# A change to a kernel

A Trainium2 kernel in raw Bass. Each change is traced through the code before it is run; then its result is given, and at the end why.

## The inputs

From the reference program:

~~~python
D_MODEL = 1024
BATCH = 1
SEQ = 256
DEPTH = 2
HEAD_DIM = 64
ROPE_THETA = 10000.0
A_HEADS = 8
A_CONFIGS = ((128, 1), (512, 4), (2048, 16))
B_HEADS = 8
B_KV_HEADS = 2
B_WINDOW = 128
C_HEADS = 8
IDX_HEADS = 8
IDX_DIM = 64
TOPK_MAX = 256
QUERY_BLOCK = 128
BAND_BLOCK = 128
D_FF = 2816
LN_EPS = 1e-5
DN_ALPHA = (2 * DEPTH) ** 0.25
DN_BETA = (8 * DEPTH) ** -0.25
A_W = A_HEADS * HEAD_DIM
B_QW = B_HEADS * HEAD_DIM
B_KW = B_KV_HEADS * HEAD_DIM
C_W = C_HEADS * HEAD_DIM
IN_SIZES = (A_W, A_W, A_W,
            B_QW, B_KW, B_KW,
            C_W, HEAD_DIM, HEAD_DIM,
            IDX_HEADS * IDX_DIM, IDX_DIM, IDX_HEADS,
            D_MODEL, D_MODEL, D_MODEL)
D_IN = sum(IN_SIZES)
D_ATTN = D_MODEL // 2
ATTN_HEADS = D_ATTN // HEAD_DIM
Q_BLOCK = 128
D_CONV = D_MODEL // 4
CONV_K = 3
D_POOL = D_MODEL // 4
POOL_WINDOWS = (2, 4, 8, 16)
POOL_GROUPS = len(POOL_WINDOWS)
POOL_GROUP_DIM = D_POOL // POOL_GROUPS
POOL_OUT_DIM = D_MODEL // POOL_GROUPS
def setup_inputs(seed=0):
    out = dict(first_inputs(seed))
    for name, value in second_inputs(seed + 1).items():
        if name != "x":
            out[name + "_2"] = value
    return out
def setup_inputs(seed=0):
    import zlib
    import numpy as np
    out = dict(_drawn_inputs(seed))
    spreads = {}
    factors = {'sink_b': 8.0, 'q_norm_g_2': 8.0, 'k_norm_g_2': 8.0, 'norm_ffn_g_2': 2.988}
    for name, (base, spread) in spreads.items():
        noise = np.random.default_rng([zlib.crc32(name.encode()), seed]).standard_normal(out[name].shape)
        drawn = base * np.exp(spread * noise) if base else spread * noise
        out[name] = __import__('jax').numpy.asarray(drawn.astype(out[name].dtype))
    for name, factor in factors.items():
        out[name] = (out[name] * factor).astype(out[name].dtype)
    return out
~~~

## The kernel

This version passes the check below. Parts that the changes do not touch are left out, as marked.

~~~python
from contextlib import ExitStack
import numpy as np
import concourse.bass as bass
from concourse import mybir
F32 = mybir.dt.float32
F32R = mybir.dt.float32r
I32 = mybir.dt.int32
ALU = mybir.AluOpType
ACT = mybir.ActivationFunctionType
AX = mybir.AxisListType.X
P = 128
SEQ, DM, LAYERS = 256, 1024, 2
TT = SEQ // P
KT = DM // P
HD = 64
HEADS = 8
DFF = 2816
PANEL = 512
FJ = DFF // 256
RING = 3
CH = 2048
# ... lines 22 to 24 left out
LAG = 16
# ... lines 26 to 32 left out
CHUNKS = {"ffn": 3 * FJ, "mix1": 36, "mix2": 30}
BASE = [sum(CHUNKS[kind] for kind in PHASES[:ph]) for ph in range(len(PHASES) + 1)]
G = [base // RING for base in BASE]
FFNS = [ph for ph, kind in enumerate(PHASES) if kind == "ffn"]
# ... lines 37 to 41 left out
def two_pi_parts():
    rest, parts = 2 * np.pi, []
    for _ in range(4):
        step = 2.0 ** (np.floor(np.log2(rest)) - 7)
        part = np.floor(rest / step) * step
# ... lines 47 to 49 left out
def shape_constants():
# ... lines 51 to 59 left out
    inv = 10000.0 ** (-np.arange(0, HD, 2) / HD)
    wide = np.concatenate(
        [np.eye(P), np.broadcast_to(np.concatenate([inv, inv]), (P, HD)), mask_a, mask_b, causal, up_to], 1)
    pool = np.zeros((P, 2, SEQ))
    for ch in range(2):
        for half in range(2):
            w = (2, 4, 8, 16)[2 * ch + half]
            pool[64 * half:64 * half + 64, ch] = 1.0 / np.minimum(np.arange(SEQ) + 1.0, w)
    return {"c_wide": wide.astype(np.float32), "c_pool": pool.astype(np.float32)}
def build_program(nc, d, out):
    with ExitStack() as ctx:
        def sem(name):
            return ctx.enter_context(nc.semaphore(name))
        def sb(name, shape, dt=F32, scope=ctx):
# ... lines 74 to 88 stand in the diff
        mask_a, mask_b, causal, up_to = (wide[:, P + HD + i * SEQ:P + HD + (i + 1) * SEQ] for i in range(4))
        cos = sb("cos", [P, TT, HD])
        sin = sb("sin", [P, TT, HD])
        stats = sb("stats", [P, TT, 2, 6])
        mean_var = sb("mean_var", [P, TT, 2])
        var_eps = sb("var_eps", [P, TT, 16])
        rstd = sb("rstd", [P, TT, 16])
        sum_sq = sb("sum_sq", [P, TT, 2])
        qk_var = sb("qk_var", [P, 2, TT, HEADS])
        qk_rstd = sb("qk_rstd", [P, 2, TT, HEADS])
        minus_half = sb("minus_half", [P, 16])
        with ExitStack() as ff:
# ... lines 101 to 110 stand in the diff
            turns = sb("turns", [P, TT, HD], scope=ff)
            hn = sb("hn", [P, TT, DM], scope=ff)
            mix_gain = sb("mix_gain", [P, DM], scope=ff)
        with ExitStack() as mx:
            q_raw = sb("q_raw", [P, TT, PANEL], scope=mx)
            rope_out = sb("rope_out", [P, TT, PANEL], scope=mx)
            S_sb = sb("S_sb", [P, 6, PANEL], scope=mx)
            merged = S_sb[:, 0:4, :].rearrange("p (t n) c -> p t (n c)", t=TT)
            misc = sb("misc", [P, TT, MISC_W], scope=mx)
            gates = sb("gates", [P, TT, 3 * DM], scope=mx)
            qi_T = sb("qi_T", [P, 4, SEQ], scope=mx)
            qc_T = sb("qc_T", [P, 4, SEQ], scope=mx)
            kx_T = sb("kx_T", [P, 4, SEQ], scope=mx)
            va = sb("va", [P, TT, 512], scope=mx)
            pT = sb("pT", [P, CH], scope=mx)
            bias_c = sb("bias_c", [P, TT, SEQ], scope=mx)
            max8 = sb("max8", [P, TT, 8], scope=mx)
            nmax = sb("nmax", [P, TT, 3, HEADS], scope=mx)
            rsum = sb("rsum", [P, TT, 3, HEADS], scope=mx)
            rinv = sb("rinv", [P, TT, HEADS], scope=mx)
            sink = sb("sink", [P, HEADS], scope=mx)
# ... lines 132 to 160 stand in the diff
        u_pad = misc[:].rearrange("p t c -> p (t c)")[:, 0:2 * (LAG + SEQ)].rearrange("p (c s) -> p c s", c=2)
        kx_flat = kx_T[:].rearrange("p a b -> p (a b)")
        run_a = kx_flat[:, 0:2 * (LAG + SEQ)].rearrange("p (c s) -> p c s", c=2)
        neg_cT = kx_flat[:, 2 * (LAG + SEQ):2 * (LAG + SEQ) + SEQ]
        window_d = bias_c
        logf_wide = pT[:, 0:2 * P].rearrange("p (t c) -> p t c", t=TT)
        relu = pT[:, 0:1024].rearrange("p (b c) -> p b c", b=2)
        qa_T = qi_T
        addend = [tmp[:], pT[:, 0:PANEL]]
        o_tile = [S_sb[:, 0, :], S_sb[:, 1, :]]
# ... lines 171 to 178 left out
        raw_loaded = [sem(f"raw_loaded{i}") for i in range(RING)]
        misc_loaded = [sem(f"misc_loaded{i}") for i in range(2)]
        hi_done = sem("hi_done")
        lo_done = sem("lo_done")
        chunk_used = sem("chunk_used")
        x_ready = sem("x_ready")
        xT_psum = sem("xT_psum")
        xT_hi_done = sem("xT_hi_done")
        xT_lo_done = sem("xT_lo_done")
# ... lines 188 to 193 stand in the diff
        hT_lo_done = sem("hT_lo_done")
        acc_ready = sem("acc_ready")
        ln_step = [sem(f"ln_step{tok}") for tok in range(TT)]
        var_ready = sem("var_ready")
        rstd_ready = sem("rstd_ready")
        gb_loaded = sem("gb_loaded")
        stored = sem("stored")
        sink_loaded = sem("sink_loaded")
        rope_step = sem("rope_step")
# ... lines 203 to 231 left out
        class Mixer:
            def __init__(self, tag, jobs, order, total, last_chunk, ready_no, first_gate, first_branch):
                self.ticket = {job: k for k, job in enumerate(jobs)}
# ... lines 235 to 257 left out
        def chunk_no(g, i):
            return g * RING + (i + 1)
        def slot(ph, i):
            return EXTRA if i == 0 else (BASE[ph] + i - ph - 1) % RING
        def wait_slot(act, ph, g, i):
            if i == 0:
                if ph:
                    act.wait_ge(chunk_used, chunk_no(G[ph - 1], 0) + RING)
            elif i < 4:
                act.wait_ge(chunk_used, chunk_no(g, i) - 1)
            else:
                act.wait_ge(chunk_used, chunk_no(g, i))
        def sp_chunk(sp, g, i, pieces):
            sp.wait_ge(lo_done, chunk_no(g, i))
# ... lines 272 to 277 left out
        def act_split(act, ph, g, i, n=CH):
            act.wait_ge(raw_loaded[i % RING], loaded(g, i))
            wait_slot(act, ph, g, i)
            act.activation(cut(w_hi, slot(ph, i), n), cut(w_raw, i % RING, n), ACT.Copy).then_inc(hi_done, 1)
# ... lines 282 to 286 left out
        def dve_split(dve, ph, g, i, n=CH):
            dve.wait_ge(hi_done, chunk_no(g, i))
            dve.tensor_tensor(cut(w_lo, slot(ph, i), n), cut(w_raw, i % RING, n), cut(w_hi, slot(ph, i), n).bitcast(F32),
                              ALU.subtract).then_inc(lo_done, 1)
        def three(pe, dst, hi, lo, whi, wlo, start, stop):
            pe.matmul(dst, hi, whi, start=start, stop=False, skip_group_check=True)
            pe.matmul(dst, hi, wlo, start=False, stop=False, skip_group_check=True)
            return pe.matmul(dst, lo, whi, start=False, stop=stop, skip_group_check=True)
        def pe_part(pe, at, dst, tok, k0, nk, first, last, hiT, loT, n=PANEL, col=0, pitch=PANEL):
# ... lines 296 to 302 left out
        def pe_transposes(pe, ph, buf, ready, base, tok):
            for half in range(2):
# ... lines 305 to 307 left out
                for q in range(4):
                    kt = 4 * half + q
                    mm = pe.transpose(T[half][:, q * P:(q + 1) * P], buf[:, tok, kt * P:(kt + 1) * P], ident)
                mm.then_inc(xT_psum, 1)
        def pe_first_panel(pe, ph, g, banks, ready, src, n=PANEL):
            for tok in range(TT):
                pe_transposes(pe, ph, *src, tok)
                for h in range(2):
                    pe.wait_ge(lo_done, chunk_no(g, h) + RING)
                    pe.wait_ge(xT_lo_done, ph * 4 + (2 * tok + h + 1))
                    mm = pe_part(pe, slot(ph, h), banks[tok], tok, 4 * h, 4, h == 0, h == 1, xT_hi, xT_lo, n)
                    if tok == 1:
                        mm.then_inc(chunk_used, 1)
                    elif h == 1:
                        mm.then_inc(ready, 1)
        def act_xT(act, ph, tok):
            for half in range(2):
                act.wait_ge(xT_psum, ph * 4 + (2 * tok + half + 1))
                act.activation(xT_hi[:, 4 * half:4 * half + 4, tok * P:(tok + 1) * P],
                               T[half].rearrange("p (k c) -> p k c", k=4), ACT.Copy).then_inc(xT_hi_done, 1)
        def dve_xT(dve, ph, tok, halves=(0, 1)):
            for half in halves:
                dve.wait_ge(xT_hi_done, ph * 4 + (2 * tok + half + 1))
                o = (slice(None), slice(4 * half, 4 * half + 4), slice(tok * P, (tok + 1) * P))
                dve.tensor_tensor(xT_lo[o], T[half].rearrange("p (k c) -> p k c", k=4),
                                  xT_hi[o].bitcast(F32), ALU.subtract).then_inc(xT_lo_done, 1)
        def sp_ffn(sp, ph, w_in, w_out, after_first=None):
            g = G[ph]
            def load_in(gg, i, k, h):
                v = w_raw[:, i % RING, :].rearrange("p (t s c) -> p t s c", t=4, s=2)
                sp_chunk(sp, gg, i, [(v[:, :, s, :], w_in[h, :, :, s, bass.ds(k * 256, 256)]) for s in range(2)])
            def load_out(gg, i, k):
                v = w_raw[:, i % RING, :].rearrange("p (t c) -> p t c", t=2)
                sp_chunk(sp, gg, i, [(v[:, t, :], w_out[bass.ds(k * 256 + t * P, P), :]) for t in range(2)])
            load_in(g, 0, 0, 0)
            if after_first is not None:
# ... lines 344 to 346 left out
            load_in(g, 3, 1, 1)
            load_out(g, 4, 0)
            if ph < PH2:
                sp_gain_bias(sp, ph, d["ln_g"][ph // 3, ph % 3, :], d["ln_b"][ph // 3, ph % 3, :])
            if ph < LAST and PHASES[ph + 1] == "mix2":
                sp.wait_ge(x_ready, ph * 4 + 4)
                sp.dma_start(mix_gain[:], d["norm_mix_g_2"][(ph + 1 - PH2) // 2].partition_broadcast(P)).then_inc(gain_loaded, 16)
            with sp.Fori(1, FJ - 1) as j:
                load_in(g + j, 2, j + 1, 0)
# ... lines 356 to 382 stand in the diff
            pe_first_panel(pe, ph, g, O[0:2], gu_ready, src)
            def h_transposes():
# ... lines 385 to 417 stand in the diff
                for tok in range(TT):
                    if tok == 0:
                        act.wait_ge(gu_ready, f * FJ + 1)
                    else:
# ... lines 422 to 499 stand in the diff
        def banks_of(ph):
            return FFN_BANKS if PHASES[ph] == "ffn" else MIX_BANKS
        def wait_bank(dve, ph, tok, n):
            ends = BASE[ph + 1] + RING
            if tok == 0:
                dve.wait_ge(acc_ready, ACC_BEFORE[ph] + n + 1)
            elif n == 1:
                dve.wait_ge(chunk_used, ends)
            elif PHASES[ph] == "ffn":
                dve.wait_ge(acc_ready, ACC_BEFORE[ph] + 3)
            else:
                dve.wait_ge(chunk_used, ends - 1)
        def ln_sum(dve, ph, tok, n):
            wait_bank(dve, ph, tok, n)
            xs = x[:, tok, n * PANEL:(n + 1) * PANEL]
            dve.scalar_tensor_tensor(xs, xs, DN_ALPHA, banks_of(ph)[tok][n][:, :], ALU.mult,
                                     ALU.add).then_inc(ln_step[tok], 1)
            dve.wait_ge(ln_step[tok], ph * LN_STEPS + 2 * n + 1)
            dve.bn_stats(stats[:, tok, n, :], xs).then_inc(ln_step[tok], 1)
        def ln_variance(dve, ph, tok):
# ... lines 520 to 522 left out
            dve.tensor_scalar(var_eps[:, tok, 0:1], mean_var[:, tok, 1:2], LN_EPS, None, ALU.add).then_inc(var_ready, 1)
        def ln_apply(dve, ph, tok, rstd_no):
            dve.wait_ge(gb_loaded, ph * 32 + 32)
            dve.wait_ge(rstd_ready, rstd_no)
            for n in range(2):
                c = slice(n * PANEL, (n + 1) * PANEL)
                dve.scalar_tensor_tensor(x[:, tok, c], x[:, tok, c], mean_var[:, tok, 0:1], gb[:, 0, c],
                                         ALU.subtract, ALU.mult).then_inc(ln_step[tok], 1)
                dve.wait_ge(ln_step[tok], ph * LN_STEPS + 6 + n)
                dve.scalar_tensor_tensor(x[:, tok, c], x[:, tok, c], rstd[:, tok, 0:1], gb[:, 1, c],
                                         ALU.mult, ALU.add).then_inc(x_ready, 1)
        def pool_rstd(pool, no, tok):
            pool.wait_ge(var_ready, no)
# ... lines 536 to 540 left out
        SMALL = [O[2], O[3], T[0], T[1]]
# ... lines 542 to 579 left out
        for at in ((11, 0), (11, 1), (12, 0), (13, 0), (13, 1), (14, 0), (15, 0), (16, 0)):
# ... lines 581 to 583 left out
        def sp_mix1(sp, ph, l):
# ... lines 585 to 587 left out
            for h in range(2):
                sp.wait_ge(lo_done, chunk_no(g, h))
# ... lines 590 to 612 left out
        def pe_common(pe, M, ph, l, ml):
# ... lines 614 to 623 left out
            def panel(i, n=PANEL):
                for h in range(2):
                    pe.wait_ge(lo_done, chunk_no(g, 2 * i + h) + RING)
# ... lines 627 to 632 left out
                    mm.then_inc(chunk_used, 1)
# ... lines 634 to 664 left out
            def branch(i, n, half):
                ch = M.last_chunk(i)
                pe.wait_ge(lo_done, chunk_no(g, ch) + RING)
# ... lines 668 to 674 left out
                mm.then_inc(chunk_used, 1)
# ... lines 676 to 683 left out
            def out_product(n, chunk):
                par = (M.total + n) % 2
                pe.wait_ge(lo_done, chunk_no(g, chunk) + RING)
# ... lines 687 to 689 left out
                mm.then_inc(chunk_used, 1)
            def out_product_end(chunk):
                for tok in range(TT):
                    for n in range(2):
                        if tok == 0:
                            pe.wait_ge(lo_done, chunk_no(g, chunk + n) + RING)
                        mm = pe_part(pe, slot(ph, chunk + n), m_banks(M.total + n)[tok], tok, 4, 4, False, True, xT_hi, xT_lo)
                        mm.then_inc(chunk_used if tok == 1 else acc_ready, 1)
# ... lines 698 to 769 left out
        def act_common(act, M, ph, l):
# ... lines 771 to 775 left out
            def panel_wait(i, tok):
                if (i, tok) in M.ready_no:
                    act.wait_ge(M.panel_ready, l * M.panels + M.ready_no[i, tok])
                else:
                    act.wait_ge(chunk_used, chunk_no(g, M.last_chunk(i)) + RING)
# ... lines 781 to 798 left out
            def p_transposed(n):
                for u, (tile, heads) in enumerate(UNITS):
                    b, src = ready(("pT", n, u))
                    c = u % 4 * PANEL
                    act.activation(pT[:, c:c + PANEL], src[:, :], ACT.Copy).then_inc(M.w_free[b], 1)
            def o_split(n):
                for tok in range(TT):
                    b, src = ready(("oT", n, tok))
                    act.activation(oT_hi[n][:, :, tok * P:(tok + 1) * P], src.rearrange("p (k c) -> p k c", k=4),
                                   ACT.Copy).then_inc(M.split_hi, 1)
            def gate(i):
                for tok in range(TT):
                    panel_wait(i, tok)
                    c = (i - M.first_gate) * PANEL
                    act.activation(gates[:, tok, c:c + PANEL], m_banks(i)[tok][:, :], ACT.Tanh,
                                   scale=0.5).then_inc(M.m_free[i % 2][tok], 1)
            def merged_hi(half):
                for tok in range(TT):
                    b, src = ready(("mT", half, tok))
                    act.activation(xT_hi[:, 4 * half:4 * half + 4, tok * P:(tok + 1) * P],
                                   src.rearrange("p (k c) -> p k c", k=4), ACT.Copy, scale=0.5).then_inc(M.split_hi, 1)
            return ready, panel_wait, splits, exps, p_transposed, o_split, gate, merged_hi
        def act_mix1(act, ph, l):
            g = G[ph]
            M = M1
            ready, panel_wait, splits, exps, p_transposed, o_split, gate, merged_hi = act_common(act, M, ph, l)
            def to_q_raw(r):
                for tok in range(TT):
# ... lines 827 to 829 left out
                    act.activation(q_raw[:, tok, :], m_banks(r)[tok][:, :], ACT.Copy).then_inc(M.m_free[r % 2][tok], 1)
            for tok in range(TT):
                panel_wait(0, tok)
                act.activation(misc[:, tok, :], A[tok][:, 0:MISC_W], ACT.Copy).then_inc(M.m_free[0][tok], 1)
# ... lines 834 to 848 left out
            exps("B")
            splits(7)
            for tok in range(TT):
                panel_wait(6, tok)
                act.activation(va[:, tok, :], A[tok][:, :], ACT.Copy).then_inc(M.m_free[0][tok], 1)
# ... lines 854 to 857 left out
            exps("C")
# ... lines 859 to 864 left out
            exps("A")
# ... lines 866 to 880 left out
        def pool_sums(pool, M, l, ml, panels):
            s = 0
            for i, half in panels:
                for tok in range(TT):
# ... lines 885 to 888 left out
                    pool.tensor_tensor(m, m, addend[tok], ALU.add).then_inc(merge_step, 1)
                    s += 1
        def pool_mix1(pool, l):
            M = M1
            n = 0
            for r in range(ROPES):
                for tok in range(TT):
# ... lines 896 to 911 left out
                    pool.tensor_tensor(outs[-1], src, c, ALU.mult).then_inc(rope_step, 1)
                    if r or tok:
                        pool.wait_ge(rope_done, l * (ROPES * TT) + (r * TT + tok))
                    pool.tensor_tensor(t[:, :, 0:32], src[:, :, 32:64], s0, ALU.mult).then_inc(rope_step, 1)
                    pool.tensor_tensor(t[:, :, 32:64], src[:, :, 0:32], s1, ALU.mult).then_inc(rope_step, 1)
                    n += 3
                    pool.wait_ge(rope_step, l * ROPE_STEPS + n)
                    for o in outs[:-1]:
                        pool.tensor_tensor(o, outs[-1], t, ALU.add).then_inc(rope_step, 1)
# ... lines 921 to 923 left out
                    pool.tensor_tensor(outs[-1], outs[-1], t, ALU.add).then_inc(rope_done, 1)
# ... lines 925 to 929 left out
        def dve_common(dve, M, ph, l, ml):
# ... lines 931 to 938 left out
            def panel_wait(i, tok):
                if (i, tok) in M.ready_no:
                    dve.wait_ge(M.panel_ready, l * M.panels + M.ready_no[i, tok])
                else:
                    dve.wait_ge(chunk_used, chunk_no(g, M.last_chunk(i)) + RING)
            def normalise(n):
                i = M.order.index(n)
                for tile in range(TT):
                    dve.wait_ge(M.exp_done, l * M.attn + (i * 6 + (2 if tile == 0 else 6)))
                    r = rsum[:, tile, i, :]
                    if n == "B":
                        dve.wait_ge(sink_exp, l * 2 + (tile + 1))
                        dve.tensor_tensor(r, r, sinkm[:, tile, :], ALU.add).then_inc(M.rinv_step, 1)
                        dve.wait_ge(M.rinv_step, l * M.recips + (2 * tile + 1))
                    dve.reciprocal(rinv[:, tile, :], r).then_inc(M.rinv_step, 1)
                    k = 2 * tile + 2 if n == "B" else 2 * ("B" in M.order) + 2 * i + tile + 1
                    dve.wait_ge(M.rinv_step, l * M.recips + k)
                    b, src = ready(("pv", n, tile))
                    dve.tensor_tensor(o_tile[tile].rearrange("p (h e) -> p h e", e=HD),
                                      src.rearrange("p (h e) -> p h e", e=HD),
                                      rinv[:, tile, :].unsqueeze(2).broadcast_to([P, HEADS, HD]),
                                      ALU.mult).then_inc(M.w_free[b], 1)
            def o_split(n):
                for tok in range(TT):
# ... lines 963 to 965 left out
                    dve.tensor_tensor(oT_lo[n][o], src.rearrange("p (k c) -> p k c", k=4),
                                      oT_hi[n][o].bitcast(F32), ALU.subtract).then_inc(M.w_free[b], 1)
            def merge(i, gate, half, sums):
                for tok in range(TT):
# ... lines 970 to 974 left out
                    dve.scalar_tensor_tensor(m if sums is None else addend[tok], gates[:, tok, c:c + PANEL], 1.0,
                                             m_banks(i)[tok][:, :], ALU.add, ALU.mult).then_inc(M.m_free[i % 2][tok], 1)
            def merged_lo(half):
                for tok in range(TT):
# ... lines 979 to 981 left out
                    dve.scalar_tensor_tensor(xT_lo[o], src.rearrange("p (k c) -> p k c", k=4), 0.5,
                                             xT_hi[o].bitcast(F32), ALU.mult, ALU.subtract).then_inc(M.w_free[b], 1)
            return ready, splits, panel_wait, normalise, o_split, merge, merged_lo
        def dve_mix1(dve, ph, l):
# ... lines 986 to 994 left out
            step = [0]
# ... lines 996 to 998 left out
            def stepped_wait():
                dve.wait_ge(acc_step, l * ACC_STEPS + step[0])
# ... lines 1001 to 1032 left out
            def logits(n):
# ... lines 1034 to 1036 left out
                for u, (tile, heads) in enumerate(UNITS):
# ... lines 1038 to 1040 left out
                         "C": bias_c[:, tile, 0:keys]}[n]
                    s = S_sb[:, u, :].rearrange("p (h k) -> p h k", k=keys)
                    dve.scalar_tensor_tensor(s, src.rearrange("p (h k) -> p h k", k=keys), SCALE,
                                             m.unsqueeze(1).broadcast_to([P, len(heads), keys]),
                                             ALU.mult, ALU.add).then_inc(M.w_free[b], 1)
# ... lines 1046 to 1048 left out
                    if n == "B":
# ... lines 1050 to 1055 left out
                        if u in (1, 5):
                            dve.wait_ge(M.smax, l * M.attn + (u + 1))
                            dve.tensor_tensor(sinkm[:, tile, :], nmax[:, tile, i, :], sink[:],
                                              ALU.add).then_inc(smax_step, 1)
# ... lines 1060 to 1105 left out
        def dve_head(dve, ph, tok, gain, rstd_no):
            dve.wait_ge(row_sq[tok], (ph - PH2) * 2 + 2)
            dve.scalar_tensor_tensor(var_eps[:, tok, 0:1], sum_sq[:, tok, 0:1], RMS_EPS, sum_sq[:, tok, 1:2], ALU.add,
                                     ALU.add).then_inc(var_ready, 1)
# ... lines 1110 to 1112 left out
            for n in range(2):
                c = slice(n * PANEL, (n + 1) * PANEL)
                dve.scalar_tensor_tensor(hn[:, tok, c], x[:, tok, c], rstd[:, tok, 0:1], gain[:, c],
                                         ALU.mult, ALU.mult).then_inc(hn_ready, 1)
        def dve_tail(dve, ph, tok, n):
            wait_bank(dve, ph, tok, n)
            xs = x[:, tok, n * PANEL:(n + 1) * PANEL]
            dve.tensor_tensor(xs, xs, banks_of(ph)[tok][n][:, :], ALU.add).then_inc(x_ready, 1)
        def sp_mix2(sp, ph, l):
# ... lines 1122 to 1131 left out
            sp.dma_start(wf_raw[:], forget_columns).then_inc(small_loaded, 16)
            sp.dma_start(forget[:, 0, 0, :], d["forget_b_2"][l].partition_broadcast(P)).then_inc(small_loaded, 16)
            sp.dma_start(qk_gain[:, 0, :], d["k_norm_g_2"][l].partition_broadcast(P)).then_inc(small_loaded, 16)
            sp.dma_start(qk_gain[:, 1, :], d["q_norm_g_2"][l].partition_broadcast(P)).then_inc(small_loaded, 16)
            with nc.allow_non_contiguous_dma(reason="a channel's taps, one channel per partition"):
                for c in range(2):
                    taps = d["conv_w_2"][l].rearrange("j (c p) -> c p j", p=P)[c]
                    sp.dma_start(conv_taps[:, c, :], taps).then_inc(small_loaded, 16)
            sp.dma_start(inv_count[:], d["c_pool"]).then_inc(small_loaded, 16)
# ... lines 1141 to 1159 left out
        def pe_mix2(pe, ph, l):
# ... lines 1161 to 1183 left out
            def running_sums():
# ... lines 1185 to 1192 left out
                pe.matmul(dst[:, P:SEQ], logf_wide[:, 1, :], up_to[:, 0:P], start=False, stop=True,
                          skip_group_check=True).then_inc(M.w_ready[b], 1)
            def channel_panel(i):
                for h in range(2):
                    pe.wait_ge(lo_done, chunk_no(g, 2 * i + h) + RING)
# ... lines 1198 to 1208 left out
                    mm.then_inc(chunk_used, 1)
            def pool_product():
                pe.wait_ge(lo_done, chunk_no(g, POOL_CHUNK) + RING)
                pe.wait_ge(pool_lo_done, l + 1)
                for i in (11, 12):
                    half = slice(64 * (i - 11), 64 * (i - 11) + 64)
                    for tok in range(TT):
# ... lines 1216 to 1222 left out
                        mm.then_inc(*((M.panel_ready, 1) if i == 11 or tok == 0 else (chunk_used, 1)))
            def conv_product():
                pe.wait_ge(lo_done, chunk_no(g, CONV_CHUNK) + RING)
                pe.wait_ge(conv_lo_done, l + 1)
                for i in (13, 14):
                    for tok in range(TT):
# ... lines 1229 to 1231 left out
                        mm.then_inc(*((M.panel_ready, 1) if i == 13 or tok == 0 else (chunk_used, 1)))
# ... lines 1233 to 1275 left out
        def act_mix2(act, ph, l):
            g = G[ph]
            M = M2
            ready, panel_wait, splits, exps, p_transposed, o_split, gate, merged_hi = act_common(act, M, ph, l)
# ... lines 1280 to 1287 left out
            act.activation(wf[:, :, 0:HEADS], wf_raw[:], ACT.Copy).then_inc(wf_hi_done, 1)
# ... lines 1289 to 1735 left out
~~~

## The check

Each version is built for the chip and then run in the instruction-level simulator with its race detector on. The run must end, and the outputs must be finite and agree with the reference within bounds. A version can fail by a data race, a semaphore race, a deadlock, NaN or inf, wrong values, a read of memory that it has not written, or a refusal by the build. The simulator fills memory that was never written with NaN and refuses most reads of bytes that still belong to an earlier tile.

## Change 1, to the kernel above

~~~diff
--- before.py
+++ after.py
@@ -74,15 +74,44 @@
             return scope.enter_context(nc.sbuf_tensor(name, shape, dt))
         def bank(name):
             return ctx.enter_context(nc.psum_tensor(name, [P, PANEL], F32))
-        A = [bank("bankA0"), bank("bankA1")]
+        gate_banks = ctx.enter_context(nc.psum_tensor("bankG", [P, 2, PANEL], F32))
+        up_banks = ctx.enter_context(nc.psum_tensor("bankU", [P, 2, PANEL], F32))
         O = [bank(f"bankO{i}") for i in range(4)]
-        T = [bank("bankT0"), bank("bankT1")]
-        w_raw = sb("w_raw", [P, RING, CH])
+        A = [gate_banks[:, 0, :], up_banks[:, 0, :]]
+        T = [gate_banks[:, 1, :], up_banks[:, 1, :]]
         w_hi = sb("w_hi", [P, RING + 1, CH], F32R)
         w_lo = sb("w_lo", [P, RING + 1, CH], F32R)
+        xT = sb("xT", [P, KT, 2, SEQ], F32R)
+        xT_hi, xT_lo = xT[:, :, 0, :], xT[:, :, 1, :]
+        with ExitStack() as down:
+            hT_hi = sb("hT_hi", [P, 2, SEQ], F32R, scope=down)
+            hT_lo = sb("hT_lo", [P, 2, SEQ], F32R, scope=down)
+            last_hi = sb("last_hi", [P, 2, SEQ], F32R, scope=down)
+            last_lo = sb("last_lo", [P, 2, SEQ], F32R, scope=down)
+        oT_hi = {"B": sb("oT_hiB", [P, 4, SEQ], F32R)}
+        oT_lo = {"B": sb("oT_loB", [P, 4, SEQ], F32R)}
+        with ExitStack() as channels:
+            conv_hi = sb("conv_hi", [P, 2, SEQ], F32R, scope=channels)
+            conv_lo = sb("conv_lo", [P, 2, SEQ], F32R, scope=channels)
+            pool_hi = sb("pool_hi", [P, 2, SEQ], F32R, scope=channels)
+            pool_lo = sb("pool_lo", [P, 2, SEQ], F32R, scope=channels)
+            z_pad = sb("z_pad", [P, 2, 2 + SEQ], scope=channels)
+            run_b = sb("run_b", [P, 2, LAG + SEQ], scope=channels)
+            inv_count = sb("inv_count", [P, 2, SEQ], scope=channels)
+            conv_taps = sb("conv_taps", [P, 2, 3], scope=channels)
+            wf_raw = sb("wf_raw", [P, KT, HEADS], scope=channels)
+            wf = sb("wf", [P, KT, 2 * HEADS], F32R, scope=channels)
+            qk_gain = sb("qk_gain", [P, 2, HD], scope=channels)
+            forget = sb("forget", [P, 4, TT, HEADS], scope=channels)
+        oT_hi["C"] = sb("oT_hiC", [P, 4, SEQ], F32R)
+        oT_lo["C"] = sb("oT_loC", [P, 4, SEQ], F32R)
+        with ExitStack() as early:
+            ka_T = sb("ka_T", [P, 4, SEQ], scope=early)
+            rope_tmp = sb("rope_tmp", [P, PANEL], scope=early)
+        oT_hi["A"] = sb("oT_hiA", [P, 4, SEQ], F32R)
+        oT_lo["A"] = sb("oT_loA", [P, 4, SEQ], F32R)
+        w_raw = sb("w_raw", [P, RING, CH])
         x = sb("x", [P, TT, DM])
-        xT_hi = sb("xT_hi", [P, KT, SEQ], F32R)
-        xT_lo = sb("xT_lo", [P, KT, SEQ], F32R)
         wide = sb("wide", [P, 128 + 4 * SEQ + HD])
         ident = wide[:, 0:P]
         inv_freq = wide[:, P:P + HD]
@@ -101,10 +130,8 @@
             gb = sb("gb", [P, 2, DM], scope=ff)
             h_sb = sb("h_sb", [P, 512], scope=ff)
             th_sb = sb("th_sb", [P, 512], scope=ff)
-            hT_hi = sb("hT_hi", [P, 2, SEQ], F32R, scope=ff)
-            hT_lo = sb("hT_lo", [P, 2, SEQ], F32R, scope=ff)
-            last_hi = sb("last_hi", [P, 2, SEQ], F32R, scope=ff)
-            last_lo = sb("last_lo", [P, 2, SEQ], F32R, scope=ff)
+            g_sb = sb("g_sb", [P, 2, SEQ], scope=ff)
+            u_sb = sb("u_sb", [P, 2, SEQ], scope=ff)
             pos_i = sb("pos_i", [P, TT], I32, scope=ff)
             pos_f = sb("pos_f", [P, TT], scope=ff)
             ang = sb("ang", [P, TT, HD], scope=ff)
@@ -132,29 +159,6 @@
             sinkm = sb("sinkm", [P, TT, HEADS], scope=mx)
             tmp = sb("tmp", [P, PANEL], scope=mx)
             qb_T = sb("qb_T", [P, 4, SEQ], scope=mx)
-            oT_hi = {"B": sb("oT_hiB", [P, 4, SEQ], F32R, scope=mx)}
-            oT_lo = {"B": sb("oT_loB", [P, 4, SEQ], F32R, scope=mx)}
-            with ExitStack() as m1:
-                oT_hi["C"] = sb("oT_hiC", [P, 4, SEQ], F32R, scope=m1)
-                oT_lo["C"] = sb("oT_loC", [P, 4, SEQ], F32R, scope=m1)
-                with ExitStack() as early:
-                    ka_T = sb("ka_T", [P, 4, SEQ], scope=early)
-                    rope_tmp = sb("rope_tmp", [P, PANEL], scope=early)
-                oT_hi["A"] = sb("oT_hiA", [P, 4, SEQ], F32R, scope=m1)
-                oT_lo["A"] = sb("oT_loA", [P, 4, SEQ], F32R, scope=m1)
-            with ExitStack() as m2:
-                conv_hi = sb("conv_hi", [P, 2, SEQ], F32R, scope=m2)
-                conv_lo = sb("conv_lo", [P, 2, SEQ], F32R, scope=m2)
-                pool_hi = sb("pool_hi", [P, 2, SEQ], F32R, scope=m2)
-                pool_lo = sb("pool_lo", [P, 2, SEQ], F32R, scope=m2)
-                z_pad = sb("z_pad", [P, 2, 2 + SEQ], scope=m2)
-                run_b = sb("run_b", [P, 2, LAG + SEQ], scope=m2)
-                inv_count = sb("inv_count", [P, 2, SEQ], scope=m2)
-                conv_taps = sb("conv_taps", [P, 2, 3], scope=m2)
-                wf_raw = sb("wf_raw", [P, KT, HEADS], scope=m2)
-                wf = sb("wf", [P, KT, 2 * HEADS], F32R, scope=m2)
-                qk_gain = sb("qk_gain", [P, 2, HD], scope=m2)
-                forget = sb("forget", [P, 4, TT, HEADS], scope=m2)
         q2_T, k2_T = qi_T, qc_T
         oT_hi["D"], oT_lo["D"] = oT_hi["B"], oT_lo["B"]
         cx_sb, cb_sb = qb_T[:, 0:2, :], qb_T[:, 2:4, :]
@@ -188,6 +192,10 @@
         gu_ready = sem("gu_ready")
         th_ready = sem("th_ready")
         t1_done = sem("t1_done")
+        gl_copied = sem("gl_copied")
+        gate_summed = sem("gate_summed")
+        ul_copied = sem("ul_copied")
+        up_summed = sem("up_summed")
         h_ready = sem("h_ready")
         hT_psum = sem("hT_psum")
         hT_hi_done = sem("hT_hi_done")
@@ -356,27 +364,35 @@
                 load_in(g + j, 3, j + 1, 1)
                 load_out(g + j, 4, j)
             load_out(g, 32, FJ - 1)
-        H_STEPS = FJ + 1
+        GATE_STEPS, UP_STEPS = FJ - 1, FJ
+        TH_STEPS, H_STEPS, HT_STEPS = FJ + 1, FJ + 2, FJ + 1
         def pe_ffn(pe, ph, src):
             g, f = G[ph], FFNS.index(ph)
-            def down(i, tok, first, last, hi, lo, done=None):
-                for n in range(2):
+            def down(i, tok, columns, first, last, hi, lo, done=None):
+                for n in columns:
                     mm = pe_part(pe, slot(ph, i), O[2 * tok + n], tok, 0, 2, first, last, hi, lo, col=n * PANEL, pitch=DM)
                     if done is not None:
                         mm.then_inc(done[n], 1)
                 return mm
-            def gate_up(gg, i, between=None):
+            def gate_up(gg, i, k, between=None):
                 for h in range(2):
                     if h == 1 and between:
                         between()
                     pe.wait_ge(lo_done, chunk_no(gg, i + h) + RING)
-                    for s in range(2):
+                    for s, banks in enumerate((gate_banks, up_banks)):
+                        if h == 0:
+                            if s == 0:
+                                pe.wait_ge(gate_summed, f * GATE_STEPS + (k - 1))
+                            else:
+                                pe.wait_ge(up_summed, f * UP_STEPS + (k - 1))
                         for q in range(2):
                             for t in range(4):
                                 c = t * PANEL + s * 256 + q * P
-                                mm = three(pe, A[s][:, q * SEQ:(q + 1) * SEQ], w_hi[:, slot(ph, i + h), c:c + P],
-                                           w_lo[:, slot(ph, i + h), c:c + P], xT_hi[:, 4 * h + t, :],
-                                           xT_lo[:, 4 * h + t, :], h == 0 and q == 0 and t == 0, h == 1 and t == 3)
+                                at, kt = slot(ph, i + h), 4 * h + t
+                                pe.matmul(banks[:, q, :], w_hi[:, at, c:c + P], xT[:, kt, :, :].rearrange("p u c -> p (u c)"),
+                                          start=h == 0 and t == 0, stop=h == 1 and t == 3, skip_group_check=True)
+                                mm = pe.matmul(banks[:, q, 0:SEQ], w_lo[:, at, c:c + P], xT_hi[:, kt, :], start=False,
+                                               stop=h == 1 and t == 3, skip_group_check=True)
                         if h == 1 and s == 0:
                             mm.then_inc(gu_ready, 1)
                     mm.then_inc(chunk_used, 1)
@@ -385,33 +401,34 @@
                 for tok in range(TT):
                     pe.wait_ge(h_ready, f * H_STEPS + (tok + 1))
                     for t in range(2):
-                        mm = pe.transpose(T[0][:, (2 * t + tok) * P:(2 * t + tok + 1) * P],
+                        mm = pe.transpose(O[2][:, (2 * t + tok) * P:(2 * t + tok + 1) * P],
                                           h_sb[:, tok * 256 + t * P:tok * 256 + (t + 1) * P], ident)
                 mm.then_inc(hT_psum, 1)
-            gate_up(g, 2, between=h_transposes)
-            pe.wait_ge(hT_lo_done, f * FJ + 1)
+            both = range(2)
+            gate_up(g, 2, 1, between=h_transposes)
+            pe.wait_ge(hT_lo_done, f * HT_STEPS + 1)
             pe.wait_ge(lo_done, chunk_no(g, 4) + RING)
             for tok in range(TT):
-                mm = down(4, tok, True, False, hT_hi, hT_lo)
+                mm = down(4, tok, both, True, False, hT_hi, hT_lo)
             mm.then_inc(chunk_used, 1)
             with pe.Fori(1, FJ - 2) as j:
-                pe.wait_ge(h_ready, f * H_STEPS + (j + 2))
-                gate_up(g + j, 2)
-                pe.wait_ge(hT_lo_done, f * FJ + (j + 1))
+                gate_up(g + j, 2, j + 1)
+                pe.wait_ge(hT_lo_done, f * HT_STEPS + (j + 1))
                 pe.wait_ge(lo_done, chunk_no(g + j, 4) + RING)
                 for tok in range(TT):
-                    mm = down(4, tok, False, False, hT_hi, hT_lo)
+                    mm = down(4, tok, both, False, False, hT_hi, hT_lo)
                 mm.then_inc(chunk_used, 1)
-            pe.wait_ge(h_ready, f * H_STEPS + FJ)
-            gate_up(g, 29)
-            pe.wait_ge(hT_lo_done, f * FJ + (FJ - 1))
+            gate_up(g, 29, FJ - 1)
+            pe.wait_ge(hT_lo_done, f * HT_STEPS + (FJ - 1))
             pe.wait_ge(lo_done, chunk_no(g, 31) + RING)
-            down(31, 0, False, False, hT_hi, hT_lo)
-            pe.wait_ge(hT_lo_done, f * FJ + FJ)
+            down(31, 0, both, False, False, hT_hi, hT_lo)
+            down(31, 1, (0,), False, False, hT_hi, hT_lo)
+            pe.wait_ge(hT_lo_done, f * HT_STEPS + FJ)
             pe.wait_ge(lo_done, chunk_no(g, 32) + RING)
-            down(32, 0, False, True, last_hi, last_lo, (acc_ready, acc_ready))
-            down(31, 1, False, False, hT_hi, hT_lo).then_inc(chunk_used, 1)
-            down(32, 1, False, True, last_hi, last_lo, (acc_ready, chunk_used))
+            down(32, 0, both, False, True, last_hi, last_lo, (acc_ready, acc_ready))
+            down(31, 1, (1,), False, False, hT_hi, hT_lo).then_inc(chunk_used, 1)
+            pe.wait_ge(hT_lo_done, f * HT_STEPS + (FJ + 1))
+            down(32, 1, both, False, True, last_hi, last_lo, (acc_ready, chunk_used))
         def act_ffn(act, ph, prefetch, before_last=None):
             g, f = G[ph], FFNS.index(ph)
             def first_tanh():
@@ -422,78 +439,117 @@
                         act.wait_ge(chunk_used, chunk_no(g, 1) + RING)
                     act.activation(th_sb[:, tok * 256:(tok + 1) * 256], O[tok][:, 0:256], ACT.Tanh,
                                    scale=0.5).then_inc(th_ready, 1)
+            def gate_low(k):
+                act.wait_ge(gu_ready, f * FJ + (k + 1))
+                act.wait_ge(t1_done, f * TH_STEPS + (k + 1))
+                act.activation(g_sb[:], gate_banks[:, :, SEQ:], ACT.Copy).then_inc(gl_copied, 1)
             def tanh(k):
+                act.wait_ge(gate_summed, f * GATE_STEPS + k)
                 act.wait_ge(h_ready, f * H_STEPS + (k + 1))
-                act.wait_ge(gu_ready, f * FJ + (k + 1))
-                act.activation(th_sb[:], A[0][:, :], ACT.Tanh, scale=0.5).then_inc(th_ready, 1)
-            def hT(k, dst, gg=None):
+                act.activation(th_sb[:].rearrange("p (t c) -> p t c", t=2), g_sb[:], ACT.Tanh,
+                               scale=0.5).then_inc(th_ready, 1)
+            def up_low(k, used):
+                act.wait_ge(chunk_used, used)
+                act.wait_ge(h_ready, f * H_STEPS + (k + 1))
+                act.activation(u_sb[:], up_banks[:, :, SEQ:], ACT.Copy).then_inc(ul_copied, 1)
+            def hT(k, gg):
                 act.wait_ge(h_ready, f * H_STEPS + (k + 2))
-                if gg is not None:
-                    act.wait_ge(chunk_used, chunk_no(gg, 1) + RING)
-                act.activation(dst[:], h_sb[:].rearrange("p (t c) -> p t c", t=2), ACT.Copy).then_inc(hT_hi_done, 1)
+                act.wait_ge(chunk_used, chunk_no(gg, 1) + RING)
+                act.activation(hT_hi[:], h_sb[:].rearrange("p (t c) -> p t c", t=2), ACT.Copy).then_inc(hT_hi_done, 1)
             first_tanh()
             act_split(act, ph, g, 4)
             act.wait_ge(hT_psum, f + 1)
-            act.activation(hT_hi[:], T[0].rearrange("p (k c) -> p k c", k=2), ACT.Copy).then_inc(hT_hi_done, 1)
+            act.activation(hT_hi[:], O[2].rearrange("p (k c) -> p k c", k=2), ACT.Copy).then_inc(hT_hi_done, 1)
             act_split(act, ph, g, 5)
+            gate_low(1)
             tanh(1)
+            up_low(1, chunk_no(g, 3) + RING)
             act_split(act, ph, g, 6)
-            hT(1, hT_hi, g + 1)
+            hT(1, g + 1)
             with act.Fori(1, FJ - 2) as j:
                 act_split(act, ph, g + j, 4)
                 act_split(act, ph, g + j, 5)
+                gate_low(j + 1)
                 tanh(j + 1)
+                up_low(j + 1, chunk_no(g + j, 3) + RING)
                 act_split(act, ph, g + j, 6)
-                hT(j + 1, hT_hi, g + (j + 1))
+                hT(j + 1, g + (j + 1))
             act_split(act, ph, g, 31)
             act_split(act, ph, g, 32)
             prefetch(0)
             if before_last is not None:
                 before_last()
+            gate_low(FJ - 1)
             tanh(FJ - 1)
-            hT(FJ - 1, last_hi)
+            up_low(FJ - 1, chunk_no(g, 30) + RING)
+            for tok in range(TT):
+                act.wait_ge(h_ready, f * H_STEPS + (FJ + 1 + tok))
+                c = slice(tok * P, (tok + 1) * P)
+                act.activation(last_hi[:, :, c], h_sb[:].rearrange("p (t c) -> p t c", t=2)[:, :, c],
+                               ACT.Copy).then_inc(hT_hi_done, 1)
             prefetch(1)
         def dve_ffn(dve, ph, h_scale, prefetch, before_last=None):
             g, f = G[ph], FFNS.index(ph)
-            def swiglu(n, th, gate, up, h, wait_up=None):
+            def first_swiglu(tok):
+                n = f * TH_STEPS + (tok + 1)
+                c = slice(tok * 256, (tok + 1) * 256)
+                th = th_sb[:, c]
                 dve.wait_ge(th_ready, n)
-                dve.scalar_tensor_tensor(th, th, 1.0, gate, ALU.add, ALU.mult).then_inc(t1_done, 1)
+                dve.scalar_tensor_tensor(th, th, 1.0, O[tok][:, 0:256], ALU.add, ALU.mult).then_inc(t1_done, 1)
                 dve.wait_ge(t1_done, n)
-                if wait_up is not None:
-                    dve.wait_ge(chunk_used, wait_up)
-                dve.scalar_tensor_tensor(h, th, h_scale, up, ALU.mult, ALU.mult).then_inc(h_ready, 1)
-            def step(k, gg, i):
-                swiglu(f * H_STEPS + (k + 2), th_sb[:], A[0][:, :], A[1][:, :], h_sb[:], chunk_no(gg, i) + RING)
-            def hT(k, hi, lo):
-                dve.wait_ge(hT_hi_done, f * FJ + (k + 1))
-                dve.tensor_tensor(lo[:], h_sb[:].rearrange("p (t c) -> p t c", t=2), hi[:].bitcast(F32),
+                dve.scalar_tensor_tensor(h_sb[:, c], th, h_scale, O[tok][:, 256:512], ALU.mult, ALU.mult).then_inc(h_ready, 1)
+            def gate(k):
+                dve.wait_ge(gl_copied, f * GATE_STEPS + k)
+                dve.tensor_tensor(g_sb[:], gate_banks[:, :, 0:SEQ], g_sb[:], ALU.add).then_inc(gate_summed, 1)
+                dve.wait_ge(th_ready, f * TH_STEPS + (k + 2))
+                th = th_sb[:].rearrange("p (t c) -> p t c", t=2)
+                dve.scalar_tensor_tensor(th, th, 1.0, g_sb[:], ALU.add, ALU.mult).then_inc(t1_done, 1)
+            def up(k, no, cols=slice(0, SEQ)):
+                dve.wait_ge(ul_copied, f * GATE_STEPS + k)
+                u = u_sb[:, :, cols]
+                dve.tensor_tensor(u, up_banks[:, :, 0:SEQ][:, :, cols], u, ALU.add).then_inc(up_summed, 1)
+                dve.wait_ge(up_summed, f * UP_STEPS + no)
+                dve.wait_ge(t1_done, f * TH_STEPS + (k + 2))
+                dve.scalar_tensor_tensor(h_sb[:].rearrange("p (t c) -> p t c", t=2)[:, :, cols],
+                                         th_sb[:].rearrange("p (t c) -> p t c", t=2)[:, :, cols], h_scale, u,
+                                         ALU.mult, ALU.mult).then_inc(h_ready, 1)
+            def hT(k):
+                dve.wait_ge(hT_hi_done, f * HT_STEPS + (k + 1))
+                dve.tensor_tensor(hT_lo[:], h_sb[:].rearrange("p (t c) -> p t c", t=2), hT_hi[:].bitcast(F32),
                                   ALU.subtract).then_inc(hT_lo_done, 1)
             dve_split(dve, ph, g, 2)
             dve_split(dve, ph, g, 3)
             for tok in range(TT):
-                c = slice(tok * 256, (tok + 1) * 256)
-                swiglu(f * H_STEPS + (tok + 1), th_sb[:, c], O[tok][:, 0:256], O[tok][:, 256:512], h_sb[:, c])
+                first_swiglu(tok)
             dve_split(dve, ph, g, 4)
-            dve.wait_ge(hT_hi_done, f * FJ + 1)
-            dve.tensor_tensor(hT_lo[:], T[0].rearrange("p (k c) -> p k c", k=2), hT_hi[:].bitcast(F32),
+            dve.wait_ge(hT_hi_done, f * HT_STEPS + 1)
+            dve.tensor_tensor(hT_lo[:], O[2].rearrange("p (k c) -> p k c", k=2), hT_hi[:].bitcast(F32),
                               ALU.subtract).then_inc(hT_lo_done, 1)
             dve_split(dve, ph, g, 5)
-            step(1, g, 3)
+            gate(1)
+            up(1, 1)
             dve_split(dve, ph, g, 6)
-            hT(1, hT_hi, hT_lo)
+            hT(1)
             with dve.Fori(1, FJ - 2) as j:
                 dve_split(dve, ph, g + j, 4)
                 dve_split(dve, ph, g + j, 5)
-                step(j + 1, g + j, 3)
+                gate(j + 1)
+                up(j + 1, j + 1)
                 dve_split(dve, ph, g + j, 6)
-                hT(j + 1, hT_hi, hT_lo)
+                hT(j + 1)
             dve_split(dve, ph, g, 31)
             dve_split(dve, ph, g, 32)
             prefetch(0)
             if before_last is not None:
                 before_last()
-            step(FJ - 1, g, 30)
-            hT(FJ - 1, last_hi, last_lo)
+            gate(FJ - 1)
+            for tok in range(TT):
+                up(FJ - 1, FJ - 1 + tok, slice(tok * P, (tok + 1) * P))
+            for tok in range(TT):
+                c = slice(tok * P, (tok + 1) * P)
+                dve.wait_ge(hT_hi_done, f * HT_STEPS + (FJ + tok))
+                dve.tensor_tensor(last_lo[:, :, c], h_sb[:].rearrange("p (t c) -> p t c", t=2)[:, :, c],
+                                  last_hi[:, :, c].bitcast(F32), ALU.subtract).then_inc(hT_lo_done, 1)
             prefetch(1)
         FFN_BANKS, MIX_BANKS = [O[0:2], O[2:4]], [[O[0], A[0]], [O[1], A[1]]]
         LN_STEPS = 7
~~~

### Trace

1. Hunks in order.
 - Allocation: `bankA0/1` and `bankT0/1` become `gate_banks`, `up_banks`, each [P, 2, 512]. `xT` packs hi and lo per kt. The `down` scope is followed by `oT_*B`, and `channels` by `oT_*C`, `early` and `oT_*A`. `w_raw` moves after them.
 - `ff`: four hT/last buffers leave; `g_sb`, `u_sb` enter.
 - `mx`: the oT, m1 and m2 buffers leave.
 - Four semaphores: `gl_copied`, `gate_summed`, `ul_copied`, `up_summed`.
 - PE: `gate_up` streams 512 columns; h transposes go to `O[2]`; the tail is split by tok.
 - ACT and DVE: low halves are copied, then summed; the last step goes by token halves.

2. PSUM space and operands. 2 + 2 + 4 banks of 2 KiB fill 16 KiB exactly. `banks[:, q, :]` is 512 fp32, one bank. `xT[:, kt, :, :]` has steps 256 and 1, so "(u c)" is a contiguous run of 512. `gate_banks[:, :, SEQ:]` spans two banks on a read; the Trainium skill (Advanced Engine Details and Errata) allows one instruction to read several banks. Each DVE sum has one PSUM input and one SBUF input. These operands are legal.

3. Arithmetic. For q=0, t=0, h=0, `start` covers all 512 columns of bank q. Columns 0:256 receive w_hi·x_hi, and 256:512 receive w_hi·x_lo. The next matmul adds w_lo·x_hi to 0:256. Later t and h=1 accumulate. Does q=1's start erase q=0? No, it targets the other bank. Both last matmuls carry stop; the Trainium skill (PSUM page) states that `last_mm` has no effect, and `skip_group_check=True` is set. The sum of the halves is the old three-term product.

4. Who frees the T banks before k=1? `pe_first_panel` waits `xT_lo_done` up to ph*4+4. DVE reads T only after `xT_hi_done`, so both readers have finished. The x_lo half that the 512-column operand reads is covered by the same wait.

5. `O[2]` for the transposes. At tok 0 and 1, PE waits `h_ready` 1 and 2. Prior-phase readers of `O[2]` precede the x the new phase transposes (after an ffn, `ln_sum` before `x_ready`). ACT copies `O[2]` after `hT_psum`; DVE subtracts after `hT_hi_done`. `down(4, 1, ...)` restarts `O[2]` only after `hT_lo_done` reaches f*12+1. Closed.

6. Counts with FJ=11.
 - `gate_summed`: k=1..10 gives 10 = GATE_STEPS. `gl_copied` and `ul_copied` also 10.
 - `up_summed`: 9 + 2 = 11 = UP_STEPS; the last waits are 10 and 11.
 - `th_ready`, `t1_done`: 2 + 10 = 12 = TH_STEPS.
 - `h_ready`: 2 + 9 + 2 = 13 = H_STEPS. The last ACT waits are 12 and 13.
 - `hT_hi_done`, `hT_lo_done`: 1 + 9 + 2 = 12 = HT_STEPS. PE waits 10 before chunk 31, 11 before tok 0 of chunk 32, 12 before tok 1.
 All counts agree, including at the start of f+1.

7. Gate path at k=1, 5, 10. `gate_low(k)` waits `gu_ready` k+1 and `t1_done` k+1. At k=1 that is 2; at k=5, 6, which is the t1 of k=4, the last reader of `g_sb`. At k=10 it is 11. DVE adds after `gl_copied`, ACT tanh reads after `gate_summed`, and DVE reads its own sum after `th_ready`, which follows `gate_summed`. PE rewrites the gate banks for k+1 only after `gate_summed` k. ACT and DVE never share the bank, since the add waits for the copy.

8. Up path. `up_low(1)` waits chunk 3 used, the last up matmul, and `h_ready` 2. At k=10 it waits chunk 30 and `h_ready` 11. DVE adds after `ul_copied` and waits `up_summed` before reading `u`. The removed PE wait on `h_ready` is replaced by `up_summed` k-1: PE no longer needs the product itself, because its inputs now sit in SBUF. `th_sb` is overwritten only after `h_ready` k+1.

9. Could this circle? ACT split 8 needs chunk 5 used, hence `gate_summed` 1 and `up_summed` 1. Both come from work before split 8: `gate_low(1)` and `up_low(1)` on ACT, `gate(1)` and `up(1, 1)` on DVE. Chunk 5 was split earlier. In the tail, split 32 needs chunk 29, hence sums 9 of both kinds, issued in the last loop trip (j=8). `prefetch(1)` stands after the last hi/lo work as before. No cycle.

10. Tail. `down(31, 1, (0,))` writes `O[2]` using hT of k=9, under wait 10. `down(32, 0)` reads token columns 0:128 of `last_hi` while ACT may write 128:256; the slices are disjoint. `chunk_used` still rises for 31 then 32, and `acc_ready` three times. `O[3]` receives its chunk 31 part before its chunk 32 part. `pe_part`'s body is left out, but its tok argument selects token columns for the other callers.

11. SBUF aliases outside `ff`. `down` is 8 KiB, overlaid by the two 4 KiB `oT_*B`. Those are written in a mixer after x depends on the finished down products. hT is rewritten after the first panel of the next ffn, behind the mixer's PE products. `channels` is 8192+2064+2176+2048+24+256+512+512+256 = 16040 bytes against 16384 for C and A, the same overlay as before. The total footprint is unchanged: 24 KiB left `mx`, the larger branch, and reappears outside.

12. Aliases of `ff` with `mx`. `ff` shrinks by 4 KiB, so `hn` moves from about byte 21520 to 17424 and now also meets `S_sb[:, 4:6]` and more of `misc`; hn tok 1 meets `misc` from 21520 up. Can a mixer write hit `hn` before PE transposes tok 1? `S_sb[:, 4:6]` needs logits, which need products after the first panel. `misc` in mix2 is `u_pad`; its channel panels also follow. A padding fill could be early, and its lines are left out, so its wait cannot be checked. At the end of mix2, `hn` is written after the tail sums, which depend on the reads of gates and u. `merged` ends at byte 16384, below `hn`.

13. `A` and `T` as views: `A[tok][:, 0:MISC_W]` and `T[half].rearrange(...)` fit a [P, 512] view. `xT_hi[o].bitcast(F32)` keeps the strides.

14. No printed line yields a fault. The riskiest new access is PE's rewrite of the gate and up banks, closed by `pe.wait_ge(gate_summed, ...)` and `pe.wait_ge(up_summed, ...)`. A residual risk is the moved `hn` against an unseen early write to `misc`, which would be a data race. The forecast is a pass.

Verdict before the run: it passes the check (chance of passing: 84 in 100).

### Result

The version passed the check. It also gave the right result on a Trainium2 chip.

## Why change 1 passed

A near version failed with a data race:

~~~text
PsumBankConflict: PSUM bank conflict (core 0): DVE READ(bankU) and the earlier Activation READ(bankU) both use PSUM bank 2, partitions 0-31, and nothing orders them: the earlier instruction is Activation instruction #84 and engine DVE is only synchronized with Activation instructions through #83.
Prior Instruction I-8870 : ACT Activation wait:S[h_ready]>=11 out=[dt.float32@u_sb_set+128:[[512, 128], [256, 2], [1, 128]]] in=[dt.float32@bankU_set+384:[[1024, 128], [512, 2], [1, 128]], 0, 1, 0] func=ActivationFunctionType.Copy  update:S[ul_copied]++1
[cut]
~~~

From that version to this one:

~~~diff
--- before.py
+++ after.py
@@ -449,8 +449,8 @@
                 act.activation(th_sb[:].rearrange("p (t c) -> p t c", t=2), g_sb[:], ACT.Tanh,
                                scale=0.5).then_inc(th_ready, 1)
-            def up_low(k, used, cols=slice(0, SEQ)):
+            def up_low(k, used):
                 act.wait_ge(chunk_used, used)
                 act.wait_ge(h_ready, f * H_STEPS + (k + 1))
-                act.activation(u_sb[:, :, cols], up_banks[:, :, SEQ:][:, :, cols], ACT.Copy).then_inc(ul_copied, 1)
+                act.activation(u_sb[:], up_banks[:, :, SEQ:], ACT.Copy).then_inc(ul_copied, 1)
             def hT(k, gg):
                 act.wait_ge(h_ready, f * H_STEPS + (k + 2))
@@ -482,6 +482,5 @@
             gate_low(FJ - 1)
             tanh(FJ - 1)
-            for tok in range(TT):
-                up_low(FJ - 1, chunk_no(g, 30) + RING, slice(tok * P, (tok + 1) * P))
+            up_low(FJ - 1, chunk_no(g, 30) + RING)
             for tok in range(TT):
                 act.wait_ge(h_ready, f * H_STEPS + (FJ + 1 + tok))
@@ -507,5 +506,5 @@
                 dve.scalar_tensor_tensor(th, th, 1.0, g_sb[:], ALU.add, ALU.mult).then_inc(t1_done, 1)
             def up(k, no, cols=slice(0, SEQ)):
-                dve.wait_ge(ul_copied, f * UP_STEPS + no)
+                dve.wait_ge(ul_copied, f * GATE_STEPS + k)
                 u = u_sb[:, :, cols]
                 dve.tensor_tensor(u, up_banks[:, :, 0:SEQ][:, :, cols], u, ALU.add).then_inc(up_summed, 1)
~~~

The tail is the delicate place: DVE sums the up banks in two token halves, and each sum touches the same banks that ACT copies from. In this version ACT makes one copy, `act.activation(u_sb[:], up_banks[:, :, SEQ:], ACT.Copy)`. Both halves of `up(FJ - 1, ...)` wait `ul_copied` at f*10+10, its tenth and last increment of the phase, so ACT has finished reading before DVE starts.

The near version copied by halves and waited `f * UP_STEPS + no`. For f = 0 and the first half that is 10: nine whole copies plus the first half copy. The second was still free to run. The message names it: ACT #84, `h_ready` >= 11 (k = 10), input `bankU_set+384`, columns 384:512 of each bank, output `u_sb_set+128`. DVE was synchronized only through #83, likely the first half copy. The `up_banks[:, :, 0:SEQ][:, :, cols]` read at columns 0:128 is likely the DVE side. The bytes are disjoint, but bank 2 is shared.

The deciding rule, in the message and the Trainium skill's PSUM page: two engines must be ordered per bank and 32-partition quadrant, reads against reads included. The other end, PE rewriting those banks for the next step of the same ffn, is held by `pe.wait_ge(up_summed, f * UP_STEPS + (k - 1))`.

The trace in hindsight. The forecast was right. Step 8 decided it with "DVE adds after `ul_copied`", supported by the counts of step 6: ten copies against eleven up sums. It did not ask whether the first half sum in the tail could meet an ACT read of the other half in the same bank, though one whole copy closes that. Step 7 stated the bank rule only for the gate banks.

Step 10 rested on the left-out body of `pe_part`, and step 12 on left-out lines that might fill `misc` early. The pass and the chip result show no fault from either; they do not print the waits.

To carry over. When one side of a PSUM hand-over between ACT and DVE is split into halves, check for every producer access to that bank and quadrant that the first consumer's wait covers it or that it is itself ordered after that consumer's access, since disjoint columns and read against read still conflict.
